# A change to a kernel

A Trainium2 kernel in raw Bass. Each change is traced through the code before it is run; then its result is given, and at the end why.

## The inputs

From the reference program:

~~~python
D_MODEL = 1024
BATCH = 1
SEQ = 512
DEPTH = 2
DEC_BATCH = 8
DEC_SEQ = 1
PAST_LEN = 512
PAGE_SIZE = 128
N_MIXERS = 2
N_HEADS = 16
HEAD_DIM = D_MODEL // N_HEADS
D_FF = 2816
CONV_WIDTH = 31
D_PLE = 256
Q_BLOCK = 128
RMS_EPS = 1e-6
LN_EPS = 1e-5
LOGIT_BIAS_INIT = -7.0
N_ATTN_LAYERS = (DEPTH + 1) // 2
N_CONV_LAYERS = DEPTH // 2
kernel_name = "stickbreaking_conformer_macaron_step"
~~~

The reference program's inputs, by name, type and shape:

~~~text
x_prompt: float32 [1, 512, 1024]
x_sample: float32 [8, 1, 1024]
cache_k: float32 [1, 40, 128, 16, 64]
cache_v: float32 [1, 40, 128, 16, 64]
state_conv: float32 [1, 8, 30, 1024]
page_table: int32 [8, 4]
p_prompt: float32 [2, 1, 512, 256]
p_sample: float32 [2, 8, 1, 256]
norm_ffn1: float32 [2, 1024]
ffn1_wg: float32 [2, 1024, 2816]
ffn1_wu: float32 [2, 1024, 2816]
ffn1_wd: float32 [2, 2816, 1024]
norm_mix: float32 [2, 1024]
attn_w_qkv: float32 [1, 1024, 3072]
attn_q_norm: float32 [1, 64]
attn_k_norm: float32 [1, 64]
attn_logit_bias: float32 [1, 16]
attn_w_o: float32 [1, 1024, 1024]
conv_w_in: float32 [1, 1024, 2048]
conv_w_dw: float32 [1, 31, 1024]
conv_b_dw: float32 [1, 1024]
conv_ln_g: float32 [1, 1024]
conv_ln_b: float32 [1, 1024]
conv_w_out: float32 [1, 1024, 1024]
norm_ffn2: float32 [2, 1024]
ffn2_wg: float32 [2, 1024, 2816]
ffn2_wu: float32 [2, 1024, 2816]
ffn2_wd: float32 [2, 2816, 1024]
norm_ple: float32 [2, 1024]
ple_w_gate: float32 [2, 1024, 1024]
ple_w_proj: float32 [2, 256, 1024]
~~~

## The kernel

This version passes the check below. Parts that the changes do not touch are left out, as marked.

~~~python
from collections import namedtuple
from contextlib import ExitStack
import concourse.bass as bass
from concourse import mybir
F32 = mybir.dt.float32
F32R = mybir.dt.float32r
BF16 = mybir.dt.bfloat16
I32 = mybir.dt.int32
ACT = mybir.ActivationFunctionType
ALU = mybir.AluOpType
AX = mybir.AxisListType
ds = bass.ds
P = 128
D = 1024
KD = D // P
# ... lines 16 to 18 left out
TP = 512
NT = TP // P
NS = 8
T = TP + NS
# ... lines 23 to 25 left out
NP = KD
PG = 4
UNITS = 5
# ... lines 29 to 52 left out
def build(nc, io):
    ctx = ExitStack()
    with ctx:
        def sb(name, shape, dt=F32):
            return ctx.enter_context(nc.sbuf_tensor(name, shape, dt))
        def sem(name):
            return ctx.enter_context(nc.semaphore(name))
# ... lines 60 to 63 left out
        square = sb("square", [P, 2, T])
        sumsq = sb("sumsq", [P, T])
# ... lines 66 to 71 left out
        ident = sb("ident", [P, P])
# ... lines 73 to 91 left out
        h_hi, h_lo = phase_memory(R1, ("h_hi", [P, KD, T], F32R), ("h_lo", [P, KD, T], F32R))
        x_tok, xs_tok, vec_rows, tap_rows, not_before, taps_j = phase_memory(
            RA, ("x_tok", [P, NT, D], F32), ("xs_tok", [NS, D], F32), ("vec_rows", [VECS, P], F32),
            ("tap_rows", [TAPS * KD // 2, 2, P], F32), ("not_before", [P, P], F32),
            ("taps_j", [P, 4, KD, GROUPS], F32))
        s_act2, wx_hi, s_sum = phase_memory(
            R1, ("s_act2", [P, 2, T], F32), ("wx_hi", [P, 3, BLK], F32R), ("s_sum", [P, 4, BLK], F32))
        wx_lo, wd_hi, wd_lo = phase_memory(
            2 * T * 4 + 7 * BLK * 4, ("wx_lo", [P, 3, BLK], F32R), ("wd_hi", [P, KD * P], F32R), ("wd_lo", [P, KD * P], F32R))
        a_hi, a_lo = phase_memory(RA, ("a_hi", [P, FP, T], F32R), ("a_lo", [P, FP, T], F32R))
# ... lines 102 to 104 left out
        (o_hi, o_lo, k_f, sg_p, sg_m, a_t, kc, vc, zs, runs, aw) = phase_memory(
            RA, ("o_hi", [P, KD, T], F32R), ("o_lo", [P, KD, T], F32R), ("k_f", [P, T], F32),
            ("sg_p", [P, UNITS, TP], F32), ("sg_m", [P, 4, TP], F32), ("a_t", [P, 2, 4, 3, P], F32),
            ("kc", [P, PG, D], F32), ("vc", [P, PG, D], F32),
            ("zs", [P, 2, PG, NH], F32), ("runs", [P, PG, NH], F32), ("aw", [P, 2, PG, Q], F32))
        q_all, = phase_memory(RA, ("q_all", [P, KD, T], F32))
        g_pad, g4, own_a, own_b = phase_memory(
            RA, ("g_pad", [P, 2, PAD + TP], F32), ("g4", [P, 2, 4, GW], F32), ("own_a", [P, 2, TP], F32), ("own_b", [P, 2, TP], F32))
        y, mean_4, diag4, st_rows, st = phase_memory(
            RH, ("y", [P, KD, T], F32), ("mean_4", [P, T], F32), ("diag4", [P, KD, 4, GROUPS, Q], F32),
            ("st_rows", [4 * PAD, 2, D], F32), ("st", [P, KD, NS, PAD], F32))
        g_last, cv_tok = phase_memory(RT, ("g_last", [P, KD, PAD + NS], F32), ("cv_tok", [PAD + NS, D], F32))
        c_hi, c_lo = phase_memory(RA, ("c_hi", [P, KD, T], F32R), ("c_lo", [P, KD, T], F32R))
        p_hi, p_lo, pp, out_tok, outs_tok = phase_memory(
            RA, ("p_hi", [P, KP, T], F32R), ("p_lo", [P, KP, T], F32R), ("pp", [P, KD, T], F32),
            ("out_tok", [P, 2, NT, P], F32), ("outs_tok", [NS, D], F32))
        ps = ctx.enter_context(nc.psum_tensor("ps", [P, 4, 2, 512], F32))
        s_gate2, s_up2 = s_all[:, 0:2, :], s_all[:, 2:4, :]
        in_s, in_w = s_all[:, :, :].rearrange("p a (b n) -> p (a b) n", b=2), w_raw1[:, :].rearrange("p (b n) -> p b n", b=8)
        h_sum = (in_s, in_s, in_w, in_s)
        k_raw, v_f, qk_r = s_up, s_act, s_prod
        k_tok = log_ms[:, 0:TP].rearrange("p (n f) -> p n f", n=NT)
# ... lines 127 to 133 stand in the diff
        diag_rows = nc.dram_tensor("diag_rows", (KD, P, 4 * GROUPS * Q), F32, kind="Internal").ap()
        g_rows = nc.dram_tensor("g_rows", (2, P, PAD + TP), F32, kind="Internal").ap()
        y_sum, d_sum, dev = sumsq, log_ms, s_prod
        q_rows = nc.dram_tensor("q_rows", (NS, D), F32, kind="Internal").ap()
        def halves(ap):
            return ap.rearrange("p (b n) -> p b n", b=2)
# ... lines 140 to 145 left out
        slab_lo = sem("slab_lo")
        slab_used = sem("slab_used")
        evac = sem("evac")
# ... lines 149 to 233 left out
        def load_slab(sp, n, j, src, kt):
            if not isinstance(n, int) or n:
                sp.wait_ge(slab_lo, n - 1)
            dst = w_raw[:, j, 0:kt * P].rearrange("p (k c) -> p k c", k=kt)
            sp.dma_start(dst, src).then_inc(slab_in[j], 16)
        def split_hi(act, n, half, j, cols=KD * P):
            act.wait_ge(slab_in[j], 16 * half + 16)
            if not isinstance(n, int) or n:
                act.wait_ge(slab_used, n - 1)
            act.activation(w_hi[:, j, 0:cols], w_raw[:, j, 0:cols], ACT.Copy).then_inc(slab_hi, 1)
        def split_lo(dve, n, j, cols=KD * P):
            dve.wait_ge(slab_hi, n + 1)
            dve.tensor_tensor(w_lo[:, j, 0:cols], w_raw[:, j, 0:cols], w_hi[:, j, 0:cols].bitcast(F32),
                              ALU.subtract).then_inc(slab_lo, 1)
# ... lines 248 to 258 left out
        def x_post_act(act, at_, layer, which, m, m2):
# ... lines 260 to 262 left out
            act.wait_ge(evac, at_["tile"] + m + 1)
            act.activation(h_hi[:, ds(m, 1), :].rearrange("p a t -> p (a t)"), xm, ACT.Copy,
                           scale=gain_col(layer, which, m)).then_inc(h_hi_ok, 1)
            act.activation(square[:, m2, :], xm, ACT.Square).then_inc(sq_ok, 1)
        def x_post_dve(dve, at_, layer, which, m):
            dve.wait_ge(h_hi_ok, at_["ht"] + m + 1)
            dve.scalar_tensor_tensor(h_lo[:, ds(m, 1), :].rearrange("p a t -> p (a t)"),
                                     x[:, ds(m, 1), :].rearrange("p a t -> p (a t)"), gain_col(layer, which, m),
                                     h_hi[:, ds(m, 1), :].rearrange("p a t -> p (a t)").bitcast(F32),
                                     ALU.mult, ALU.subtract).then_inc(h_lo_ok, 1)
        def x_add_pool(pool, at_, m, m2, first=False):
            pool.wait_ge(sq_ok, at_["xt"] + m + 1)
            if first:
                if at_["norm"]:
                    pool.wait_ge(stat_mm, at_["norm"])
                pool.tensor_copy(sumsq[:, :], square[:, m2, :]).then_inc(acc_ok, 1)
            else:
                pool.wait_ge(acc_ok, at_["xt"] + m)
                pool.tensor_tensor(sumsq[:, :], sumsq[:, :], square[:, m2, :], ALU.add).then_inc(acc_ok, 1)
# ... lines 282 to 287 left out
        def stat_act(act, a, s=3):
            act.preload_act_table_set(LOG_EXP)
            act.wait_ge(stat_mm, a["norm"] + 1)
            act.activation(halves(log_ms[:, :]), slot(s), ACT.Ln, scale=1.0 / D, bias=eps[:, 0:1]).then_inc(log_ok, 1)
            act.wait_ge(log_ok, a["norm"] + 1)
            act.activation(rms[:, :], log_ms[:, :], ACT.Exp, scale=-0.5).then_inc(rms_ok, 1)
        def scaled(dve, out, s, n):
            dve.wait_ge(slab_used, n + 1)
            dve.tensor_tensor(halves(out), slot(s), halves(rms[:, :]), ALU.mult).then_inc(evac, 1)
        def add_to_x(dve, s, n, m, factor):
            dve.wait_ge(slab_used, n + 1)
            xm = x[:, ds(m, 1), :].rearrange("p a (b n) -> p (a b) n", b=2)
            dve.scalar_tensor_tensor(xm, slot(s), factor, xm, ALU.mult, ALU.add).then_inc(evac, 1)
# ... lines 301 to 306 left out
        for part, pairs in enumerate(PARTS):
# ... lines 308 to 384 left out
        def up_load(sp, fi, u):
# ... lines 386 to 388 left out
            for n in range(2):
                if u == 0 and fi:
                    sp.wait_ge(slab_lo, n_in - 1 + n)
                elif u == 1 and fi == 2:
                    sp.wait_ge(h7_lo_ok, 12 * fi + 12)
                elif u == 1 and fi:
                    sp.wait_ge(slab_used, n_mix + 1)
# ... lines 396 to 402 left out
        def down_load(sp, fi, d):
# ... lines 404 to 415 left out
            sp.dma_start(down_raw(st).rearrange("p (k c) -> p k c", k=st.kt),
                         w[:, k0:k0 + st.kt, 2 * st.i * P:(2 * st.i + 2) * P]).then_inc(last_in[st.i] if st.part == LAST else down_in, 16)
# ... lines 418 to 434 left out
        def sums_dve(dve, fi, u, first, last):
            a11, a12, a21, a22 = (quarter(u % 2, b, o) for b in range(2) for o in range(2))
            s1, s3, s2, s4 = (s_sum[:, b, :].rearrange("p (k c) -> p k c", c=P) for b in range(4))
            for b, (out, one, two, op) in list(enumerate(((s1, a21, a22, ALU.add), (s3, a11, a21, ALU.subtract),
                                                          (s2, s1, a11, ALU.subtract), (s4, a12, s2, ALU.subtract))))[first:last]:
                if b == 0:
# ... lines 441 to 444 left out
                    elif fi:
                        dve.wait_ge(slab_used, at["up1", 1]["slab"] if fi == 2 else at["mixout", fi // 2]["slab"])
# ... lines 447 to 462 left out
        def mixed_act(act, fi, m):
# ... lines 464 to 471 left out
            else:
                act.wait_ge(evac, b["tile"] + m + 1)
            act.activation(st[:, 2 * n:2 * n + 2, :].rearrange("p b t -> p (b t)"), xm, ACT.Copy,
                           scale=gain_col(layer, 2 * second, m)).then_inc(h_in_ok, 1)
            def squared():
                if b["xt"] or m > 1:
                    act.wait_ge(acc_ok, b["xt"] + m - 1)
                act.activation(square[:, m % 2, :], xm, ACT.Square).then_inc(sq_ok, 1)
            act.wait_ge(h_in_ok, KD * fi + m + 1)
            if n == 0:
                act.activation(h7_hi[:, i, 0, :], st[:, 0, :], ACT.Copy).then_inc(h7_hi_ok, 1)
                squared()
            else:
                act.activation(h7_hi[:, i, 1:3, :], st[:, 2:4, :], ACT.Copy).then_inc(h7_hi_ok, 1)
                act.wait_ge(h_sum_ok, 16 * fi + 4 * i + 4)
                act.activation(h7_hi[:, i, 3:7, :], st[:, 4:8, :], ACT.Copy).then_inc(h7_hi_ok, 1)
                squared()
        def squares_dve(dve, fi, m):
            b = before_of(fi)
            dve.wait_ge(sq_ok, b["xt"] + m + 1)
            if m == 1:
                dve.wait_ge(stat_mm, b["norm"])
                dve.tensor_tensor(sumsq[:, :], square[:, 0, :], square[:, 1, :], ALU.add).then_inc(acc_ok, 2)
            elif m:
                dve.wait_ge(acc_ok, b["xt"] + m)
                dve.tensor_tensor(sumsq[:, :], sumsq[:, :], square[:, m % 2, :], ALU.add).then_inc(acc_ok, 1)
# ... lines 498 to 518 left out
        def up_hi(act, fi, u, r):
# ... lines 520 to 526 left out
            elif r in (0, 4) and n_in:
                act.wait_ge(slab_used, n_in - 1 + r // 4)
            act.activation(split_target(w_hi, wx_hi, r), split_source(u, r), ACT.Copy).then_inc(part_hi, 1)
# ... lines 530 to 533 left out
        def down_hi_act(act, fi, d):
# ... lines 535 to 545 left out
            act.activation(down_slot(w_hi, wd_hi, st), down_raw(st), ACT.Copy).then_inc(down_hi, 1)
# ... lines 547 to 551 left out
        def ffn_act(act, fi):
            layer, second = divmod(fi, 2)
            _, up, down = ffn_of(fi)
            def kept(st, p, n):
                act.wait_ge(part_mm, up_mm(fi, st.n, p))
                act.activation(block_of(st, n), bank_of(BANK[p - 1]), ACT.Copy).then_inc(kept_ok, 1)
# ... lines 558 to 575 left out
            for s, st in enumerate(PLAN):
                u, final = st.n, st.kind != "down" and st.n == len(UPS) - 1
                if st.kind != "down":
# ... lines 579 to 601 left out
                    if st.kind == "up":
                        act.wait_ge(prod_ok, up["hid"] + st.q + 1)
                        act.activation(a_hi[:, hidden_at(st), :], s_up2, ACT.Copy).then_inc(a_hi_ok, 1)
# ... lines 605 to 614 left out
        def ffn_add(dve, fi, st, n):
            dve.wait_ge(part_mm, down_mm(fi, st.n, n + 1))
            xm = halves(x[:, 2 * st.i + n, :])
            dve.scalar_tensor_tensor(xm, down_bank(st, n), 0.5, xm, ALU.mult, ALU.add).then_inc(
                evac if st.part == LAST else x_part, 1)
        def ffn_dve(dve, fi):
# ... lines 621 to 633 left out
            def whole_block(st):
# ... lines 635 to 638 left out
                dve.tensor_tensor(c, c, rms[:, :].unsqueeze(1).broadcast_to([P, 2, T]), ALU.mult).then_inc(scaled_ok, 1)
                if st.kind == "up":
                    dve.wait_ge(scaled_ok, scale_at(fi, st.n) + 1)
                    dve.wait_ge(act_fn, up["fn"] + st.q + 1)
                    dve.tensor_tensor(s_up2, s_act2[:, :, :], s_up2, ALU.mult).then_inc(prod_ok, 1)
# ... lines 644 to 708 left out
        def ffn_pe(pe, fi):
# ... lines 710 to 740 left out
            def down(st):
                d = st.n
                if d == 0:
                    pe.wait_ge(evac, up["tile"])
# ... lines 745 to 751 left out
                else:
                    pe.wait_ge(evac, down_tile + 2 * st.i - 2)
# ... lines 754 to 768 left out
            for s, st in enumerate(PLAN):
# ... lines 770 to 772 left out
                if s == 0:
                    if fi == 0:
                        pe.wait_ge(vec_ok, 4)
                    elif fi == 3:
                        pe.wait_ge(evac, at["mixout", 1]["tile"] + 4)
# ... lines 778 to 782 left out
                for p in range(4 if s == 0 else 0, 7):
# ... lines 784 to 793 left out
                    if s == 0 and p == 5:
                        pe.wait_ge(evac, up["tile"])
# ... lines 796 to 836 left out
        def load_pool(pool):
            pool.memset(ident[:, :], 0.0).then_inc(const_set, 1)
# ... lines 839 to 855 left out
            pool.tensor_copy(ident_b[:, :], ident[:, :]).then_inc(const_ok, 1)
            pool.tensor_copy(before_b[:, :], not_before[:, :]).then_inc(const_ok, 1)
            pool.tensor_tensor(head_at[:, :], ident[:, 0:NH], ident[:, Q:Q + NH], ALU.add).then_inc(const_ok, 1)
            for n in (2, 3):
                pool.wait_ge(const_ok, 6 + n)
                pool.tensor_tensor(head_at[:, :], head_at[:, :], ident[:, n * Q:n * Q + NH], ALU.add).then_inc(const_ok, 1)
# ... lines 862 to 865 left out
        def load_pe(pe):
            pe.wait_ge(const_ok, 1)
            pe.wait_ge(first_in[0], 32)
            def turned(m):
                if m >= 2:
                    pe.wait_ge(evac, m - 1)
                for n in range(NT):
                    pe.transpose(ps[:, m % 2, 0, n * P:(n + 1) * P], x_tok[:, n, m * P:(m + 1) * P], ident[:, :])
                pe.transpose(ps[:, m % 2, 1, 0:NS], xs_tok[:, m * P:(m + 1) * P], ident[0:NS, 0:NS]).then_inc(load_t, 1)
# ... lines 875 to 887 left out
        def load_dve(dve):
            def x_in(m):
                dve.wait_ge(load_t, m + 1)
                dve.tensor_copy(x[:, m, 0:TP], ps[:, m % 2, 0, :])
                dve.tensor_copy(x[:, m, TP:T], ps[:, m % 2, 1, 0:NS]).then_inc(evac, 1)
# ... lines 893 to 902 left out
            dve.tensor_scalar(minus_bias[:, :], ps[:, 2, 1, 0:NH], -1.0, None, ALU.mult).then_inc(vec_ok, 1)
            dve.tensor_scalar(qk_gain[:, 0:1], qk_gain[:, 0:1], HD ** -0.5, None, ALU.mult).then_inc(vec_ok, 1)
# ... lines 905 to 917 left out
        M = at["mix", 0]
        k_cache_in = [sem(f"k_cache_in{g}") for g in range(PG)]
        v_cache_in = [sem(f"v_cache_in{g}") for g in range(PG)]
        sq_qk = sem("sq_qk")
        head_mm = sem("head_mm")
        head_log = sem("head_log")
        head_r = sem("head_r")
        qk_ok = sem("qk_ok")
        qt_mm = sem("qt_mm")
# ... lines 927 to 932 stand in the diff
        vt_ok = sem("vt_ok")
        k_out = sem("k_out")
        v_out = sem("v_out")
        kq_ok = sem("kq_ok")
        kp_ok = sem("kp_ok")
        z_mm = sem("z_mm")
# ... lines 939 to 941 left out
        a_ok = sem("a_ok")
# ... lines 943 to 960 left out
        TURNED = UNITS + 1
        OS = TURNED + UNITS
# ... lines 963 to 967 left out
        cs_ps = ps[:, 0, 1, HALF:HALF + PG * NH]
        def on_gpsimd(b, g):
            return b == 0
        def kp_count(b, g):
            return PG if b else g + 1
# ... lines 973 to 976 left out
        def qkv_src(c, hp):
            return io["attn_w_qkv"][0].rearrange("(k p) f -> p k f", p=P)[:, :, ds(c * D + hp * P, P)]
        q_at = lambda m: (s_gate, s_up)[m % 2]
        r_at = lambda m: (s_act, s_prod)[m % 2]
        def attn_sp(sp):
# ... lines 982 to 984 left out
            def page_of(cache, dst, done, b, g):
                page = sp.value_load(pages[0:1, b * PG + g:b * PG + g + 1], min_val=0, max_val=cache.shape[1] - 1)
                rows = cache[0].rearrange("n p h d -> n p (h d)")[ds(page, 1), :, :]
                sp.dma_start(dst[:, g, :], rows.rearrange("a p f -> p (a f)")).then_inc(done[g], 16)
            def k_page(b, g):
                page_of(io["cache_k"], kc, k_cache_in, b, g)
            def v_page(b, g):
                page_of(io["cache_v"], vc, v_cache_in, b, g)
            def q_spread(b):
                sp.dma_start(q_bc, q_rows[b:b + 1, :].broadcast_to([P, D])).then_inc(q_bc_in, 16)
# ... lines 995 to 998 left out
            sp.wait_ge(first_in[3], 16)
            sp.wait_ge(part_mm, part_at(0, STEPS))
            for g in range(PG):
                k_page(0, g)
            for g in range(PG):
                v_page(0, g)
# ... lines 1005 to 1015 stand in the diff
                    sp.wait_ge(kq_ok, PG * b - kp_count(b - 1, PG - 1))
                q_spread(b)
                for g in range(PG):
                    sp.wait_ge(zs_ok, 5 * (b - 1) + g + 1)
                    k_page(b, g)
            for hp in range(NP):
# ... lines 1022 to 1025 left out
                if hp >= 2:
                    sp.wait_ge(sv_mm, hp - 1)
                    for g in range(PG):
# ... lines 1029 to 1037 left out
                elif hp + 2 == NS:
                    for g in range(PG):
                        sp.wait_ge(zs_ok, 5 * (NS - 1) + g + 1)
                        page_of(io["cache_v"], kc, k_cache_in, NS - 1, g)
        def attn_pe(pe):
            n0, t0 = M["slab"], M["tile"]
            def part(n, j, s, kts, wait_k=None):
                return products(pe, slot(s), j, 0, kts, h_hi, h_lo, 0, kts[0] == 0, kts[-1] == KD - 1, wait_k)
            def whole(n, j, wait_k=None):
                pe.wait_ge(slab_lo, n + 1)
                pe.wait_ge(evac, t0 - n0 + n - 1)
                part(n, j, j, range(KD), wait_k).then_inc(slab_used, 1)
            def head_sums(m, c, s):
                pe.wait_ge(sq_qk, m + 1)
                for b in range(2):
                    ins = pe.matmul(ps[:, s, b, 0:HALF], head_ones[:, :], square[:, c, b * HALF:(b + 1) * HALF],
                                    start=True, stop=True)
                ins.then_inc(head_mm, 1)
            whole(n0, 0, lambda k: pe.wait_ge(h_lo_ok, M["ht"] - KD + k + 1))
            pe.wait_ge(evac, t0)
            stat_pe(pe, M)
            whole(n0 + 1, 1)
            head_sums(0, 0, 2)
            whole(n0 + 2, 0)
            pe.wait_ge(rms_ok, M["norm"] + 1)
            head_sums(1, 1, 3)
            whole(n0 + 3, 1)
            pe.wait_ge(head_log, 1)
            head_sums(2, 0, 2)
            with pe.Fori(2, NP // 2) as half:
                for j in range(2):
                    m = 2 * half + j
                    whole(n0 + m, j)
                    pe.wait_ge(head_log, m - 2)
                    head_sums(m - 1, 1 - j, 3 - j)
            def transposed(src, s, done):
# ... lines 1074 to 1085 stand in the diff
                if hp:
                    pe.wait_ge(zw_ok, 4 * hp)
                else:
                    pe.wait_ge(head_log, NP + 1)
                pe.wait_ge(qk_ok, NP + hp + 1)
                transposed(k_f, 0, kt_mm)
            def v_turned(hp):
                pe.wait_ge(evac, t0 + NP + 2 * hp + 2)
                transposed(v_f, 1, vt_mm)
            def bank_free(hp, use):
# ... lines 1096 to 1101 left out
                if use_ < TURNED:
                    pe.wait_ge(sg_ok, UNITS * hp_ + min(use_, UNITS - 1) + 1)
                elif use_ < OS:
                    pe.wait_ge(at_ok, UNITS * hp_ + use_ - TURNED + 1)
# ... lines 1106 to 1109 left out
            def scores(hp, units):
                if units[0] == 0:
                    pe.wait_ge(qk_ok, NP + hp + 1)
                if hp == 0 and units[0] == 2:
                    pe.wait_ge(qt_ok, 2)
                for u in units:
                    bank_free(hp, u)
                for n in range(2):
                    for u in units:
                        for hd, i, c in UNIT[u][n:n + 1]:
                            r = slice(hd * HD, hd * HD + HD)
                            pe.matmul(bank(hp, u)[:, c:c + (i + 1) * P], q_all[r, hp, i * P:(i + 1) * P],
# ... lines 1122 to 1137 left out
            def turned(hp, u):
                pe.wait_ge(a_ok, UNITS * hp + u + 1)
# ... lines 1140 to 1145 left out
            def output_a(hp):
                pe.wait_ge(at_ok, UNITS * hp + 4)
# ... lines 1148 to 1155 left out
            def output_b(hp):
                pe.wait_ge(at_ok, UNITS * hp + 5)
# ... lines 1158 to 1162 left out
            def sample_values(b):
# ... lines 1164 to 1166 left out
                for g in range(PG):
                    if b < NS - 1:
                        pe.wait_ge(v_cache_in[g], 16 * b + 16)
                    else:
                        pe.wait_ge(k_cache_in[g], 16 * NS + 16)
                for c in range(2):
                    for g in range(PG):
                        ins = pe.matmul(sv_banks(b)[c][g * Q:(g + 1) * Q, :], aw[:, b % 2, g, :], v[:, g, c * TP:(c + 1) * TP],
# ... lines 1175 to 1186 left out
            def sample_sums(b):
# ... lines 1188 to 1191 left out
                pe.matmul(cs_ps[:, 0:(PG - 1) * NH], ones[:, :],
                          runs[:, 0:PG - 1, :].rearrange("p g c -> p (g c)"), start=False, stop=True).then_inc(cs_mm, 1)
            def chunk(hp, c):
                s = c // 4
                n = n0 + NP + 2 * hp + 2 + s
                if c % 4 == 0:
                    pe.wait_ge(slab_lo, n + 1)
                    pe.wait_ge(evac, t0 + NP + 2 * hp + 1 + s)
# ... lines 1200 to 1207 left out
                if hp + 1 < NP:
                    ins = part(n, s, s, range(c % 4 * 2, c % 4 * 2 + 2))
                    if c % 4 == 3:
                        ins.then_inc(slab_used, 1)
                else:
                    if c == 0:
# ... lines 1214 to 1225 stand in the diff
                scores(hp, (0, 1))
                scores(hp, (2, 3))
                v_turned(hp)
                scores_last(hp)
                chunk(hp, 0)
                chunk(hp, 1)
# ... lines 1232 to 1282 left out
        def attn_out_pe(pe):
            n0, t0 = at["mixout", 0]["slab"], at["mixout", 0]["tile"]
# ... lines 1285 to 1288 left out
            for m in range(2):
                products(pe, slot(m), m, 0, range(KD), o_hi, o_lo, 0, True, True, None, (1,)).then_inc(slab_used, 1)
            with pe.Fori(1, KD // 2) as half:
                for j in range(2):
                    m = 2 * half + j
                    pe.wait_ge(slab_lo, n0 + m + 1)
                    pe.wait_ge(evac, t0 + m - 1)
                    products(pe, slot(j), j, 0, range(KD), o_hi, o_lo, 0, True, True).then_inc(slab_used, 1)
        def attn_act(act, prev):
            n0, t0 = M["slab"], M["tile"]
            def squares(m, src, c, t):
                act.wait_ge(evac, t + 1)
                act.activation(square[:, c, :], src[:, :], ACT.Square).then_inc(sq_qk, 1)
            def factor(m, s, dst):
                if not isinstance(m, int) or m:
                    act.wait_ge(head_r, m)
                act.wait_ge(head_mm, m + 1)
# ... lines 1306 to 1311 stand in the diff
                if not isinstance(m, int) or m > 2:
                    if not isinstance(m, int) or m > 4:
                        act.wait_ge(qk_ok, m - 4)
                    factor(m - 3, 3 - j, r_at(1 - j))
            for j in range(2):
                hi_free(act, 0, j)
                split_hi(act, n0 + j, n0 // 2, j)
                prev(j)
            stat_act(act, M)
            for m in range(2, 6):
                q_step(m, m // 2, m % 2)
# ... lines 1323 to 1328 stand in the diff
                squares(NP + hp, k_raw, 0, t0 + NP + 2 * hp)
            def k_factor(hp):
                act.wait_ge(qk_ok, NP + hp)
# ... lines 1332 to 1341 stand in the diff
                act.wait_ge(kt_mm, hp + 1)
                act.activation(k_tok[:, :, :].rearrange("p n f -> p (n f)"), flat(0), ACT.Copy).then_inc(kt_ok, 1)
                act.activation(kvs_tok[:, 0, :], ps[0:NS, 0, 1, 0:P], ACT.Copy).then_inc(kt_ok, 1)
                act.wait_ge(kt_ok, 2 * hp + 2)
                act.dma_start(io["new_k_prompt"][0, 0].rearrange("(n p) h d -> p n (h d)", p=P)[:, :, ds(hp * P, P)],
                              k_tok[:, :, :]).then_inc(k_out, 16)
                act.dma_start(io["new_k_sample"][0].rearrange("b a h d -> b (a h d)")[:, ds(hp * P, P)],
                              kvs_tok[:, 0, :]).then_inc(k_out, 16)
            def v_tokens(hp):
# ... lines 1351 to 1355 left out
                act.activation(v_tok[hp % 2].rearrange("p n f -> p (n f)"), flat(1), ACT.Copy).then_inc(vt_ok, 1)
                act.activation(kvs_tok[:, 1, :], ps[0:NS, 1, 1, 0:P], ACT.Copy).then_inc(vt_ok, 1)
# ... lines 1358 to 1362 left out
            def sigmoids(hp, u):
                n = UNITS * hp + u
                act.wait_ge(z_mm, n + 1)
                if n >= 4:
                    act.wait_ge(a_ok, n - 3)
                if hp:
                    act.wait_ge(t_mm, n - UNITS + 1)
                spans = ((UNIT[u][0][0], 0, TP, u),) if u < 4 else ((0, 0, 2 * P, 4), (1, 2 * P, TP, 5))
# ... lines 1371 to 1378 left out
            def turned(hp, u):
                act.wait_ge(t_mm, UNITS * hp + u + 1)
# ... lines 1381 to 1383 left out
                if u < 4:
                    hd, i, c = UNIT[u][0]
                    dst = a_t[:, hd, :, i - 1, :]
                else:
                    dst, src = a_t[:, :, 0:2, 0, :], src.rearrange("p (e s) t -> p e s t", e=2)
                act.activation(dst, src, ACT.Copy).then_inc(at_ok, 1)
# ... lines 1390 to 1402 left out
                act.wait_ge(ls_ok, 3 * b + 2)
                act.activation(ls[:, :, :], ls[:, :, :], ACT.Ln, bias=1.0).then_inc(ls_ok, 1)
            def sample_hi(b):
                act.wait_ge(os_mm, b + 1)
                act.activation(sample_at(o_hi, b), os_at(b), ACT.Copy).then_inc(os_hi_ok, 1)
            k_squares(0)
# ... lines 1409 to 1415 stand in the diff
            def pair_out(hp):
                act.wait_ge(o_mm, hp + 1)
                act.activation(o_hi[:, ds(hp, 1), 0:TP].rearrange("p a t -> p (a t)"), bank(hp, OUT),
                               ACT.Copy).then_inc(o_hi_ok, 1)
            for hp in range(NP - 1):
                sigmoids(hp, 0)
# ... lines 1422 to 1465 left out
        def attn_dve(dve, prev_evac, prev_lo):
            n0, t0 = M["slab"], M["tile"]
            def normed(m, dst, src, factor, c):
                dve.wait_ge(head_r, m + 1)
                dve.scalar_tensor_tensor(dst, src[:, :], qk_gain[:, c:c + 1], factor[:, :],
                                         ALU.mult, ALU.mult).then_inc(qk_ok, 1)
            def q_normed(m, j):
                dve.wait_ge(evac, t0 + m + 1)
                normed(m, q_all[:, ds(m, 1), :].rearrange("p a t -> p (a t)"), q_at(j), r_at(j), 0)
            def q_step(m, j):
                if not isinstance(m, int) or m > 4:
                    dve.wait_ge(qk_ok, m - 3)
                elif m == 4:
                    dve.wait_ge(qk_ok, 1)
# ... lines 1480 to 1494 left out
            def k_evac(hp):
                dve.wait_ge(qk_ok, NP + hp)
# ... lines 1497 to 1501 left out
            def ready(hp):
                dve.wait_ge(evac, t0 + NP + 2 * hp + 1)
                if hp:
                    dve.wait_ge(z_mm, UNITS * hp)
# ... lines 1506 to 1514 left out
            def weights(hp, u):
# ... lines 1516 to 1518 left out
                dve.tensor_tensor(sg_p[:, u, 0:TP - 1], sg_p[:, u, 0:TP - 1], sg_m[:, n % 4, 1:TP],
                                  ALU.mult).then_inc(a_ok, 1)
            def page_scores(b, g):
                if on_gpsimd(b, g):
                    dve.wait_ge(kp_ok, kp_count(b, g))
                else:
                    dve.wait_ge(q_bc_in, 16 * b + 16)
                    dve.wait_ge(k_cache_in[g], 16 * b + 16)
                    dve.tensor_tensor(kc[:, g, :], kc[:, g, :], q_bc, ALU.mult).then_inc(kq_ok, 1)
                    dve.wait_ge(kq_ok, PG * b + g + 1 - kp_count(b, g))
# ... lines 1529 to 1533 left out
            def page_bias(b):
                z = zs[:, b % 2, :, :]
                dve.wait_ge(zs_ok, 5 * b + 4)
                dve.tensor_tensor(z, z, bias[:, :].unsqueeze(1).broadcast_to([P, PG, NH]), ALU.add).then_inc(zs_ok, 1)
# ... lines 1538 to 1552 left out
            def sample_own(b):
# ... lines 1554 to 1556 left out
                for c in range(2):
                    dve.tensor_tensor(own_heads[c].rearrange("p j (h d) -> p j h d", d=HD),
# ... lines 1559 to 1561 left out
                                      ALU.mult).then_inc(sv_ok, 1)
# ... lines 1563 to 1578 left out
            for hp in range(NP):
# ... lines 1580 to 1593 left out
                if more:
# ... lines 1595 to 1597 left out
                    if hp == 0:
                        for g in range(PG):
# ... lines 1600 to 1616 left out
                    sample_own(hp - 1)
                    sample_lo(hp - 2)
                    sample_lo(hp - 1)
                    pair_lo(hp)
                    sample_own(hp)
                    sample_lo(hp)
# ... lines 1623 to 1638 stand in the diff
        state_ok = sem("state_ok")
        g_ok = sem("g_ok")
        g4_in = [sem("g4_in0"), sem("g4_in1")]
        diag4_ok = sem("diag4_ok")
        diag_rows_in = sem("diag_rows_in")
        diag4_in = [sem(f"diag4_in{k}") for k in range(KD)]
# ... lines 1645 to 1664 left out
        def conv_sp(sp):
            n0 = C["slab"]
            def both(k):
                for c in range(2):
                    src = io["conv_w_in"][0].rearrange("(k p) f -> p k f", p=P)[:, :, ds(c * D + k * P, P)]
# ... lines 1670 to 1697 left out
        def conv_pe(pe):
            n0, t0 = C["slab"], C["tile"]
            def tile(k, c, wait_h=False):
                pe.wait_ge(slab_lo, n0 + 2 * k + c + 1)
                pe.wait_ge(evac, t0 + 2 * k + c - 1)
                wait_k = (lambda k: pe.wait_ge(h_lo_ok, C["ht"] - KD + k + 1)) if wait_h else None
                products(pe, slot(c), c, 0, range(KD), h_hi, h_lo, 0, True, True, wait_k).then_inc(slab_used, 1)
# ... lines 1705 to 1722 left out
            pe.wait_ge(evac, t0)
# ... lines 1724 to 1746 left out
            pe.wait_ge(evac, t0 + 2 * KD)
# ... lines 1748 to 1760 left out
        CO = at["mixout", 1]
        def conv_out_sp(sp):
            w = io["conv_w_out"][0]
            for s in range(4):
                sp.wait_ge(slab_lo, CO["slab"] + s - 1)
# ... lines 1766 to 1769 left out
        def conv_out_pe(pe):
            n0, t0 = CO["slab"], CO["tile"]
# ... lines 1772 to 1775 left out
            for s in range(3):
                pe.wait_ge(slab_lo, n0 + s + 1)
# ... lines 1778 to 1781 left out
                ins.then_inc(slab_used, 1)
            pe.wait_ge(slab_lo, n0 + 4)
            pe.wait_ge(c_lo_ok, KD)
            for m in range(4):
                for kk in range(2):
                    ins = add(3, kk, m)
                ins.then_inc(early_mm if m < 3 else slab_used, 1)
            for m in range(4, KD):
                pe.wait_ge(slab_lo, n0 + m + 1)
                pe.wait_ge(evac, t0 + (m - 3 if m < 6 else m - 1))
                products(pe, slot(m % 2), m % 2, 0, range(KD), c_hi, c_lo, 0, True, True).then_inc(slab_used, 1)
# ... lines 1793 to 1806 left out
        def conv_out_dve(dve):
            n0 = CO["slab"]
            def add(m):
                if m < 3:
                    dve.wait_ge(early_mm, m + 1)
                else:
                    dve.wait_ge(slab_used, n0 + m + 1)
                s = m if m < 4 else m % 2
                xm = halves(x[:, m, :])
                dve.tensor_tensor(xm, slot(s), xm, ALU.add).then_inc(evac, 1)
# ... lines 1817 to 1832 left out
        def conv_act(act, prev):
# ... lines 1834 to 1838 left out
            def sigmoid(k):
                act.wait_ge(evac, C["tile"] + 2 * k + 2)
# ... lines 1841 to 1845 left out
            def squared(k):
# ... lines 1847 to 1849 left out
                act.activation(square[:, k % 2, :], dev[:, :], ACT.Square).then_inc(ysq_ok, 1)
# ... lines 1851 to 1861 left out
            act.activation(cv_tok[:, :], ps[0:PAD + NS, 0, :, :].rearrange("p b t -> p (b t)"), ACT.Copy).then_inc(tail_ok, 1)
# ... lines 1863 to 1870 left out
            for k in range(KD):
# ... lines 1872 to 1875 left out
                act.activation(c_hi[:, k, :], y[:, k, :], ACT.Copy).then_inc(c_hi_ok, 1)
        def conv_dve(dve, prev_evac, prev_lo):
            n0, t0 = C["slab"], C["tile"]
# ... lines 1879 to 1891 left out
            def state_sum():
                dve.wait_ge(state_ok, 3)
                dve.tensor_tensor(st[:, :, :, :], st[:, :, :, :],
                                  taps[:, 0:PAD * KD].rearrange("p (w k) -> p k w", k=KD).unsqueeze(2).broadcast_to(
                                      [P, KD, NS, PAD]), ALU.mult).then_inc(st_prod, 1)
                dve.wait_ge(st_prod, 1)
                dve.tensor_reduce(y[:, :, TP:T], st[:, :, :, :], AX.X, ALU.add).then_inc(ys_ok, 1)
# ... lines 1899 to 1903 left out
            def gated(k):
# ... lines 1905 to 1907 left out
                dve.tensor_tensor(g_pad[:, k % 2, PAD:PAD + TP], s_up[:, 0:TP], s_act[:, 0:TP], ALU.mult).then_inc(g_ok, 1)
                dve.tensor_tensor(g_last[:, k, :], s_up[:, TP - PAD:T], s_act[:, TP - PAD:T], ALU.mult).then_inc(g_ok, 1)
# ... lines 1910 to 1928 left out
            def finish(k):
# ... lines 1930 to 1938 left out
                dve.tensor_tensor(y[:, k, 0:TP], own_a[:, k % 2, :], own_b[:, k % 2, :], ALU.add).then_inc(y_ok, 1)
# ... lines 1940 to 1945 left out
            for k in range(1, KD):
# ... lines 1947 to 1958 left out
                if k == 5:
                    dve.wait_ge(ln_mm, 1)
                    dve.tensor_scalar(halves(mean_4[:, :]), slot(2), 2.0 / D, None, ALU.mult).then_inc(mean_4_ok, 1)
# ... lines 1962 to 1970 left out
            dve.scalar_tensor_tensor(halves(dev[:, :]), slot(2), 1.0 / D, halves(mean_4[:, :]),
                                     ALU.mult, ALU.subtract).then_inc(off_ok, 1)
            def centred(k):
# ... lines 1974 to 1976 left out
                if k < 5:
                    yk = halves(y[:, k, :])
                    dve.scalar_tensor_tensor(yk, slot(2), 1.0 / D, yk, ALU.mult, ALU.subtract).then_inc(yc_ok, 1)
# ... lines 1980 to 1986 left out
            dve.scalar_tensor_tensor(halves(s_gate[:, :]), slot(1), 1.0 / D, halves(s_act[:, :]),
                                     ALU.mult, ALU.subtract).then_inc(off_ok, 1)
            dve.tensor_scalar(halves(dev[:, :]), slot(2), 1.0 / D, None, ALU.mult).then_inc(mean_ok, 1)
# ... lines 1990 to 1992 left out
            for k in range(KD):
                dve.wait_ge(yc_ok, k + 1)
                dve.scalar_tensor_tensor(y[:, k, :], y[:, k, :], -1.0, s_up[:, :], ALU.mult, ALU.mult).then_inc(yn_ok, 1)
# ... lines 1996 to 2005 left out
        def diags_pool(pool):
            n0 = at["up1", 1]["slab"]
            pool.wait_ge(slab_used, n0)
# ... lines 2009 to 2012 left out
            pool.tensor_tensor(ident4[:, :], ident[:, 0:Q], ident[:, Q:2 * Q], ALU.add).then_inc(ident4_ok, 1)
            for g in (2, 3):
                pool.wait_ge(ident4_ok, g - 1)
                pool.tensor_tensor(ident4[:, :], ident4[:, :], ident[:, g * Q:(g + 1) * Q], ALU.add).then_inc(ident4_ok, 1)
            pool.wait_ge(ident4_ok, 3)
            pool.wait_ge(tap4_in, 64)
        def diag_pool(pool, k):
            if k:
                pool.wait_ge(diag_rows_in, 16 * k)
            pool.tensor_tensor(diag_made[:, :, :, :], ident4[:, :].unsqueeze(1).unsqueeze(1).broadcast_to([P, 4, GROUPS, Q]),
                               tap4[:, :, k, :].unsqueeze(3).broadcast_to([P, 4, GROUPS, Q]), ALU.mult).then_inc(diag4_ok, 1)
            pool.wait_ge(diag4_ok, k + 1)
            pool.dma_start(diag_rows[k], diag_made[:, :, :, :].rearrange("p g i c -> p (g i c)")).then_inc(diag_rows_in, 16)
        def conv_sums_pool(pool):
# ... lines 2027 to 2036 left out
            def add_d(k):
                pool.wait_ge(ysq_ok, k + 1)
                if k == 0:
                    pool.wait_ge(rms_ok, C["norm"] + 1)
                    pool.tensor_copy(d_sum[:, :], square[:, 0, :]).then_inc(d_sum_ok, 1)
                else:
                    pool.wait_ge(d_sum_ok, k)
                    pool.tensor_tensor(d_sum[:, :], d_sum[:, :], square[:, k % 2, :], ALU.add).then_inc(d_sum_ok, 1)
# ... lines 2045 to 2062 left out
        def ple_sp(sp, a, layer):
            n0 = a["slab"]
            for g in range(2):
                src = io["ple_w_proj"][layer].rearrange("(k p) f -> p k f", p=P)[:, :, g * 4 * P:(g + 1) * 4 * P]
                raw_free(sp, 2 * layer + 1, g)
                sp.wait_ge(slab_lo, n0 + g - 1)
# ... lines 2069 to 2080 left out
        def ple_pe(pe, a, layer):
            n0, t0 = a["slab"], a["tile"]
            pe.wait_ge(p_in, 32 * (layer + 1))
            pe.wait_ge(evac, t0 - 2)
            for k in range(KP):
                for n in range(NT):
                    pe.transpose(ps[:, 2 + k, 0, n * P:(n + 1) * P], p_tok[:, n, k * P:(k + 1) * P], ident[:, :])
                pe.transpose(ps[:, 2 + k, 1, 0:NS], ps_tok[:, k * P:(k + 1) * P], ident[0:NS, 0:NS]).then_inc(p_t, 1)
# ... lines 2089 to 2164 left out
        def ple_dve(dve, a, layer, prev_evac, prev_lo):
            n0, t0 = a["slab"], a["tile"]
# ... lines 2167 to 2229 left out
        after = {}
# ... lines 2231 to 2296 left out
~~~

## The check

Each version is built for the chip and then run in the instruction-level simulator with its race detector on. The run must end, and the outputs must be finite and agree with the reference within bounds. A version can fail by a data race, a semaphore race, a deadlock, NaN or inf, wrong values, a read of memory that it has not written, or a refusal by the build. The simulator fills memory that was never written with NaN and refuses most reads of bytes that still belong to an earlier tile.

## Change 1, to the kernel above

~~~diff
--- before.py
+++ after.py
@@ -127,7 +127,7 @@
         v_tok = (s_gate[:, 0:TP].rearrange("p (n f) -> p n f", n=NT), sumsq[:, 0:TP].rearrange("p (n f) -> p n f", n=NT))
         kvs_tok = ps_tok[:, :].rearrange("p (c f) -> p c f", c=2)
         q_bc = p_tok[:, :, :].rearrange("p n f -> p (n f)")
-        q_row = (square[0:NS, 1, 0:TP], sumsq[0:NS, 0:TP])
+        q_row = (a_t[0:NS, 0, 0:2, :, :].rearrange("p a b t -> p (a b t)")[:, 0:TP], sumsq[0:NS, 0:TP])
         own_heads = (w_raw[:, :, D:D + 2 * P], square[:, 1, 0:TP].rearrange("p (j f) -> p j f", j=2))
         ls, sps = (w_raw[:, j, D + 2 * P:D + 2 * P + PG * NH].rearrange("p (g c) -> p g c", g=PG) for j in range(2))
         taps_rows = nc.dram_tensor("taps_rows", (P, 4 * KD * GROUPS), F32, kind="Internal").ap()
@@ -927,6 +927,7 @@
         qt_ok = sem("qt_ok")
         q_rows_in = sem("q_rows_in")
         q_bc_in = sem("q_bc_in")
+        q_half_in = sem("q_half_in")
         kt_mm = sem("kt_mm")
         vt_mm = sem("vt_mm")
         kt_ok = sem("kt_ok")
@@ -1005,11 +1006,10 @@
             for hp in range(2):
                 for c in range(2):
                     kv(hp, c)
-            for c in range(2):
-                sp.wait_ge(qt_ok, c + 1)
-                sp.dma_start(q_rows[:, c * TP:(c + 1) * TP], q_row[c]).then_inc(q_rows_in, 16)
+            sp.wait_ge(qt_ok, 2)
+            sp.dma_start(q_rows[:, TP:D], q_row[1]).then_inc(q_rows_in, 16)
             sp.wait_ge(q_rows_in, 32)
-            q_spread(0)
+            sp.dma_start(q_bc[:, TP:D], q_rows[0:1, TP:D].broadcast_to([P, D - TP])).then_inc(q_bc_in, 16)
             def next_keys(b):
                 sp.wait_ge(kp_ok, kp_count(b - 1, PG - 1))
                 if b > 1:
@@ -1074,12 +1074,11 @@
                 for n in range(NT):
                     pe.transpose(ps[:, s, 0, n * P:(n + 1) * P], src[:, n * P:(n + 1) * P], ident[:, :])
                 pe.transpose(ps[0:NS, s, 1, 0:P], src[:, TP:T], ident[:, :]).then_inc(done, 1)
-            def q_turned():
-                pe.wait_ge(qk_ok, NP)
-                for c in range(2):
-                    for k in range(4):
-                        ins = pe.transpose(ps[0:NS, 3, c, k * P:(k + 1) * P], q_all[:, 4 * c + k, TP:T], ident[:, :])
-                    ins.then_inc(qt_mm, 1)
+            def q_turned(c):
+                pe.wait_ge(qk_ok, NP // 2 * (c + 1))
+                for k in range(4):
+                    ins = pe.transpose(ps[0:NS, 3, c, k * P:(k + 1) * P], q_all[:, 4 * c + k, TP:T], ident[:, :])
+                ins.then_inc(qt_mm, 1)
             def k_sums(hp):
                 head_sums(NP + hp, 0, 0)
             def k_turned(hp):
@@ -1214,12 +1213,17 @@
                         pe.wait_ge(o_lo_ok, hp)
                     products(pe, slot(s), s, 0, range(c % 4 * 2, min(c % 4 * 2 + 2, KD - 1)), o_hi, o_lo, 0,
                              c % 4 == 0, False, None, (0,))
-            whole(n0 + NP, 0)
+            pe.wait_ge(slab_lo, n0 + NP + 1)
+            pe.wait_ge(evac, t0 + NP - 1)
+            part(n0 + NP, 0, 0, range(KD // 2))
             pe.wait_ge(head_log, NP - 2)
+            q_turned(0)
+            part(n0 + NP, 0, 0, range(KD // 2, KD)).then_inc(slab_used, 1)
+            pe.wait_ge(qt_ok, 1)
             head_sums(NP - 1, 1, 3)
             whole(n0 + NP + 1, 1)
             k_sums(0)
-            q_turned()
+            q_turned(1)
             k_turned(0)
             pe.wait_ge(const_ok, 10)
             for hp in range(NP - 1):
@@ -1306,6 +1310,9 @@
                 act.activation(halves(log_ms[:, :]), slot(s), ACT.Ln, scale=1.0 / HD, bias=eps[:, 0:1]).then_inc(head_log, 1)
                 act.wait_ge(head_log, m + 1)
                 act.activation(dst[:, :], log_ms[:, :], ACT.Exp, scale=-0.5).then_inc(head_r, 1)
+            def q_copied(c):
+                act.wait_ge(qt_mm, c + 1)
+                act.activation(q_row[c], ps[0:NS, 3, c, :], ACT.Copy).then_inc(qt_ok, 1)
             def q_step(m, half, j):
                 split_hi(act, n0 + m, n0 // 2 + half, j)
                 squares(m - 2, q_at(j), j, t0 + m - 2)
@@ -1323,6 +1330,9 @@
             with act.Fori(3, NP // 2 + 1) as half:
                 for j in range(2):
                     q_step(2 * half + j, half, j)
+            q_copied(0)
+            act.wait_ge(qt_ok, 1)
+            act.dma_start(q_rows[:, 0:TP], q_row[0]).then_inc(q_rows_in, 16)
             act.wait_ge(qk_ok, NP - 2)
             factor(NP - 1, 3, s_prod)
             def k_squares(hp):
@@ -1332,10 +1342,6 @@
                 if hp:
                     act.wait_ge(k_out, 32 * hp)
                 factor(NP + hp, 0, qk_r)
-            def q_copied():
-                for c in range(2):
-                    act.wait_ge(qt_mm, c + 1)
-                    act.activation(q_row[c], ps[0:NS, 3, c, :], ACT.Copy).then_inc(qt_ok, 1)
             def k_tokens(hp):
                 if hp:
                     act.wait_ge(k_out, 32 * hp)
@@ -1409,7 +1415,8 @@
             split_hi(act, n0 + NP + 2, (n0 + NP) // 2 + 1, 0)
             k_factor(0)
             act.preload_act_table_set(SIGMOIDS)
-            q_copied()
+            q_copied(1)
+            act.wait_ge(q_rows_in, 16)
             k_tokens(0)
             def next_v(hp):
                 split_hi(act, n0 + NP + 2 * hp + 3, (n0 + NP) // 2 + hp + 1, 1)
@@ -1623,16 +1630,15 @@
         def attn_pool(pool):
             pool.wait_ge(part_mm, part_at(0, STEPS))
             pool.memset(aw[:, :, :, :], 0.0).then_inc(aw_set, 1)
-            for b in range(NS):
-                if not on_gpsimd(b, PG - 1):
-                    continue
-                pool.wait_ge(q_bc_in, 16 * b + 16)
-                if b:
-                    pool.wait_ge(a_ok, UNITS * b)
-                for g in range(PG):
-                    if on_gpsimd(b, g):
-                        pool.wait_ge(k_cache_in[g], 16 * b + 16)
-                        pool.tensor_tensor(kc[:, g, :], kc[:, g, :], q_bc, ALU.mult).then_inc(kp_ok, 1)
+            pool.wait_ge(q_rows_in, 16)
+            pool.dma_start(q_bc[:, 0:TP], q_rows[0:1, 0:TP].broadcast_to([P, TP])).then_inc(q_half_in, 16)
+            pool.wait_ge(q_half_in, 16)
+            for g in range(PG):
+                pool.wait_ge(k_cache_in[g], 16)
+                pool.tensor_tensor(kc[:, g, 0:TP], kc[:, g, 0:TP], q_bc[:, 0:TP], ALU.mult)
+            pool.wait_ge(q_bc_in, 16)
+            for g in range(PG):
+                pool.tensor_tensor(kc[:, g, TP:D], kc[:, g, TP:D], q_bc[:, TP:D], ALU.mult).then_inc(kp_ok, 1)
         C = at["mix", 1]
         state_in = sem("state_in")
         state_mm = sem("state_mm")
~~~

### Trace

1. Hunks in order.
 - `q_row[0]` moves from `square[0:NS, 1, 0:TP]` to the first 512 floats of `a_t[0:NS, 0, 0:2]`.
 - New semaphore `q_half_in`.
 - SP: keeps only the store of `q_rows[:, TP:D]` (+16 on `q_rows_in`), waits 32, then spreads only `q_bc[:, TP:D]` (+16 on `q_bc_in`).
 - PE: `q_turned` becomes `q_turned(c)`, bank (3, c), waiting `qk_ok` 4 or 8.
 - PE: slab `n0 + NP` is split into k 0..3 and 4..7 with `q_turned(0)` between; `qt_ok` 1 is waited before `head_sums(NP - 1, 1, 3)`.
 - ACT: `q_copied(c)` moves up; half 0 is stored by `act.dma_start` (+16 on `q_rows_in`).
 - ACT: `q_copied(1)` stands later, followed by `act.wait_ge(q_rows_in, 16)`.
 - Pool: waits `q_rows_in` 16, loads the first half of `q_bc`, multiplies page halves, `kp_ok` on the second halves.

2. Shapes. `a_t` is [P, 2, 4, 3, 128]; index 0 and 0:2 give 2*3... more exactly 2*3*128 = 768 columns, of which 512 are taken. In bounds. `a_t` and `q_all` share RA, but `q_all` starts at the offset of `o_hi` and has the same KD*T floats, so `a_t`, behind `o_hi`, `o_lo`, `k_f`, `sg_p` and `sg_m`, does not meet it. Earlier readers of `a_t`'s bytes include the FFN matmuls on `h7_hi`/`h7_lo`, which PE issues before `qt_mm`; the Trainium skill's TensorE page says matmuls complete in program order. The move closes for the write.

3. Does `q_turned(0)` hit live PSUM? In the loop's last trip m=6 runs `head_sums(5, 1, 3)` and m=7 runs `head_sums(6, 0, 2)`. `pe.wait_ge(head_log, NP - 2)` is 6: logs of 0..5 are done, so slot 3 is no longer read. ACT's next log, `factor(6)`, reads slot 2. Bank (3, 0) is free.

4. Are its inputs there? `qk_ok` 4 means q 0..3 normed; `q_all[:, 0..3, TP:T]` is read. For c=1, `qk_ok` 8 covers q 4..7 and also implies that the log of head 7 from slot 3 has happened, so overwriting bank (3, 1) is ordered. `head_sums(7, 1, 3)` overwrites bank (3, 0) only after `qt_ok` 1, the copy. Closed.

5. The split accumulation: the first `part` has start at k=0 and stop False; the second has start False and stop at k=7. The transposes between them write slot 3, another bank from slot 0, so no `has_written` bit of slot 0 is cleared. The waits `slab_lo n0+NP+1` and `evac t0+NP-1` equal those in `whole`.

6. Deadlock? ACT reaches `q_copied(0)` after `q_step(9)`. That step's `split_hi` needs `slab_used` n0+8, its square needs `evac` t0+8, its factor needs `head_mm` 7; PE gives all of these by the end of its loop, before the new block. PE then needs `slab_lo` n0+9, whose high part came with `q_step(8)`. It emits `qt_mm` 1, ACT copies, `qt_ok` 1 frees PE. No cycle. SP's wait for 32 is fed by ACT's store and its own. Pool waits only for DMAs already issued by others or itself.

7. Pool's products. First halves carry no increment; second halves write other columns of the same pages and increment `kp_ok`. Each Q7 core runs its own partitions' instructions in order, so completion of the second on all cores covers the first. `kp_ok` ends at 4 = `kp_count(0, 3)`; `next_keys(1)` waits for that before rewriting `q_bc`. `q_bc_in` is still 16 for sample 0, so DVE's `16 * b + 16` stays in step. `on_gpsimd` is true only for b=0, so dropping the loop loses nothing.

8. Who can satisfy `pool.wait_ge(q_rows_in, 16)`? Two DMAs raise it: ACT's store of half 0 and SP's store of half 1. SP's is issued after `sp.wait_ge(qt_ok, 2)`. The second `qt_ok` comes from `q_copied(1)`. Between `act.dma_start(q_rows[:, 0:TP], ...)` and `q_copied(1)` the printed ACT lines wait on `qk_ok`, `head_mm`, `evac`, `qt_mm` and slab semaphores, none on `q_rows_in`. The only such ACT wait stands after `q_copied(1)`.

9. So can both stores be in flight together? ACT's copy raises `qt_ok` to 2 whether or not its earlier DMA has landed. SP then issues. The DMA page of the Trainium skill says completion is not ordered across queues, that each of up to 16 engines posts its own +1, and that two DMAs in flight sharing one semaphore let a wait pass before the first has fully landed. A value of 16 can be a mixture, or SP's store alone. Pool could then read `q_rows[0:1, 0:TP]` before half 0 is written.

10. The same for `act.wait_ge(q_rows_in, 16)`, meant to free `a_t` before later `turned` copies into it: it stands exactly where SP's increments may already arrive. Only the 32 wait of SP is unambiguous. Does any other edge order SP's store behind half 0? `q_half_in` is waited only by Pool, and SP waits for `kp_ok` only later, in `next_keys`. None in the printed lines; the left-out ACT lines between `k_squares(0)` and the next hunk hold the remaining unknown.

11. Weighing. Layout, banks, accumulation and deadlock close. The fault is the 16 threshold on a semaphore shared by two unordered DMA queues. In time, half 0 starts well before half 1, so values would likely come out right; the ordering itself is missing on every schedule. The resulting DRAM hazard on `q_rows` depends on that ambiguous wait, so the semaphore race ranks ahead of a data race. The forecast is a semaphore race on `q_rows_in`.

Verdict before the run: it fails with a semaphore race (chance of passing: 24 in 100).

### Result

The version failed with a semaphore race.

~~~text
SemaphoreRace: SP (I-386) increments semaphore 181:q_rows_in from 16 to 32 and is not ordered after Pool (I-2067)'s wait for it >= 16, which can be met by Activation (I-3165) (incremented it to 16) and also by this update: on hardware the wait may pass after either.
~~~

## Trying a fix

Steps 8 to 10 found it: SP's store I-386 takes `q_rows_in` from 16 to 32, unordered after Pool's wait I-2067, met by ACT's store I-3165. ACT's own 16 wait is exposed too. Making SP's increment follow ACT's full 16 cures both waits without another semaphore.

~~~diff
--- before.py
+++ after.py
@@ -1008,4 +1008,5 @@
                     kv(hp, c)
             sp.wait_ge(qt_ok, 2)
+            sp.wait_ge(q_rows_in, 16)
             sp.dma_start(q_rows[:, TP:D], q_row[1]).then_inc(q_rows_in, 16)
             sp.wait_ge(q_rows_in, 32)
~~~

SP now issues its store only after half 0 has landed. Its increment is ordered after the increments that the 16 waits of Pool and ACT counted, so neither wait can be met by it. ACT's store needs nothing from SP's store, so no cycle appears, and the total stays 32. The remaining risk is a hidden race on `a_t`, `sumsq` or `q_bc` resting on left-out lines; the printed orders look complete. Chance of passing: 85 in 100.

The patched version passed the check.

The run confirms that no checker objection remains; the patched version was not run on a chip. The patch cures the fault: once SP waits for 16, only Activation's store can have met that wait, so the 16 waits of Pool and Activation both mean that half 0 has landed. It gives up the overlap of the two stores. A separate semaphore for Activation's store would keep it, at the cost of changing every wait meant for half 0 and SP's wait for 32.

## Why change 1 failed

The deciding rule is settled from the tools' source: an increment that a wait for at least a count did not count is safe when ordered after the wait, or after the increments that the wait counted. Here it had neither order, since `sp.wait_ge(qt_ok, 2)` follows the copies and not the landing of the first store. Before the change only SP stored both halves, and its 32 wait was the sole printed wait on the semaphore.

A chip would be exposed. The DMA page of the Trainium skill warns that with two in-flight DMAs on one semaphore a wait can pass before the first has landed, and asks for one semaphore per in-flight slot. By its rule each 8-row store likely uses k = 8, and the sequencer writes 16 − 8 = 8 at once. Two issued stores could reach 16 with no data landed, and Pool could load stale `q_rows`. Not run.

The trace in hindsight. Steps 8 and 9 decided it, and both hold in what they conclude. Step 6 is false where it says "Pool waits only for DMAs already issued": Pool also waits on `part_mm`, and can reach its wait on `q_rows_in` before Activation issues the store. The absence of a cycle still holds, since those stores do not depend on Pool's wait or on anything that Pool does after it. Step 6 is also false where it says that PE gives all that `q_step(9)` needs: `evac` t0+8 is raised by DVE, after PE's products. That order closes no cycle either. Step 8's list of Activation's waits is incomplete: `factor(NP - 1, 3, s_prod)` also waits on `head_r` and `head_log`. Neither is `q_rows_in`, so its conclusion stands. Step 10's second fault, Activation's wait of 16 on the same semaphore, is real in the printed code but not named by the message; the patched version closes it with the same SP wait. Step 10 is false where it speaks of left-out Activation lines between `k_squares(0)` and the next hunk: the hunk begins at line 1409, directly after that call. The message settles that nothing orders SP's increment after Pool's wait. The pass leaves no checker objection to the `a_t` and bank moves.

To carry over. When a wait for at least a count counts only some of the DMA increments that a semaphore receives, check that every increment it does not count is ordered after that wait or after the increments it counts; otherwise add that order, wait for the total or use a separate semaphore.
